# A change to a kernel

A Trainium2 kernel in Tile for eight cores. Each change is traced through the code before it is run; then its result is given, and at the end why.

## The inputs

From the reference program:

~~~python
D_MODEL = 1024
BATCH = 1
SEQ = 2048
DEPTH = 1
D_MIX = D_MODEL
D_RG = D_MIX // 2
D_ML = D_MIX - D_RG
RG_BLOCKS = 8
RG_BLOCK_DIM = D_RG // RG_BLOCKS
RG_C = 8.0
ML_HEADS = 4
ML_HEAD_DIM = D_ML // ML_HEADS
ML_CHUNK = 64
CONV_WIDTH = 4
D_FF = 4 * D_MODEL
EPS = 1e-6
SPLIT_SIZES = (D_RG, D_RG, D_ML, D_ML, D_ML, D_ML, ML_HEADS, ML_HEADS)
D_IN = sum(SPLIT_SIZES)
kernel_name = "hymba_rglru_mlstm_sandwich_layer"
_drawn_inputs = setup_float32
def setup_float32(seed: int = 0) -> dict:
    key = jax.random.key(0)
    ks = jax.random.split(key, 24)
    f32 = jnp.float32
    nrm = lambda k, shape, scale: jax.random.normal(k, shape, f32) * scale
    gain = lambda k, shape: 1.0 + 0.02 * jax.random.normal(k, shape, f32)
    u = jax.random.uniform(ks[9], (DEPTH, D_RG), f32, 0.9, 0.999)
    p = u ** (1.0 / RG_C)
    rg_lambda = jnp.log(p) - jnp.log1p(-p)
    ml_fgate_b = jnp.linspace(3.0, 6.0, ML_HEADS, dtype=f32)[None, :] + nrm(ks[13], (DEPTH, ML_HEADS), 0.1)
    return {
        "x": jax.random.normal(ks[0], (BATCH, SEQ, D_MODEL), f32),
        "pre_mix_gain": gain(ks[1], (DEPTH, D_MODEL)),
        "w_in": nrm(ks[2], (DEPTH, D_MODEL, D_IN), D_MODEL ** -0.5),
        "rg_conv_w": nrm(ks[3], (DEPTH, CONV_WIDTH, D_RG), CONV_WIDTH ** -0.5),
        "rg_conv_b": nrm(ks[4], (DEPTH, D_RG), 0.02),
        "rg_gate_r_w": nrm(ks[5], (DEPTH, RG_BLOCKS, RG_BLOCK_DIM, RG_BLOCK_DIM), RG_BLOCK_DIM ** -0.5),
        "rg_gate_r_b": nrm(ks[6], (DEPTH, D_RG), 0.02),
        "rg_gate_i_w": nrm(ks[7], (DEPTH, RG_BLOCKS, RG_BLOCK_DIM, RG_BLOCK_DIM), RG_BLOCK_DIM ** -0.5),
        "rg_gate_i_b": nrm(ks[8], (DEPTH, D_RG), 0.02),
        "rg_lambda": rg_lambda,
        "ml_conv_w": nrm(ks[10], (DEPTH, CONV_WIDTH, 2 * D_ML), CONV_WIDTH ** -0.5),
        "ml_conv_b": nrm(ks[11], (DEPTH, 2 * D_ML), 0.02),
        "ml_igate_b": nrm(ks[12], (DEPTH, ML_HEADS), 0.1),
        "ml_fgate_b": ml_fgate_b,
        "rg_out_gain": gain(ks[14], (DEPTH, D_RG)),
        "ml_out_gain": gain(ks[15], (DEPTH, D_ML)),
        "w_out": nrm(ks[16], (DEPTH, D_MIX, D_MODEL), D_MIX ** -0.5),
        "post_mix_gain": gain(ks[17], (DEPTH, D_MODEL)),
        "pre_mlp_gain": gain(ks[18], (DEPTH, D_MODEL)),
        "mlp_w_up": nrm(ks[19], (DEPTH, D_MODEL, D_FF), D_MODEL ** -0.5),
        "mlp_w_down": nrm(ks[20], (DEPTH, D_FF, D_MODEL), D_FF ** -0.5),
        "post_mlp_gain": gain(ks[21], (DEPTH, D_MODEL)),
    }
def setup_float32(seed=0):
    import zlib
    import numpy as np
    out = dict(_drawn_inputs(seed))
    spreads = {}
    factors = {'rg_gate_r_b': 8.0,
     'rg_gate_i_b': 8.0,
     'ml_conv_b': 6.159,
     'ml_igate_b': 200.0,
     'rg_out_gain': 94.843,
     'ml_out_gain': 83.651,
     'post_mix_gain': 10.297,
     'pre_mlp_gain': 41.835,
     'post_mlp_gain': 55.589}
    for name, (base, spread) in spreads.items():
        noise = np.random.default_rng([zlib.crc32(name.encode()), seed]).standard_normal(out[name].shape)
        drawn = base * np.exp(spread * noise) if base else spread * noise
        out[name] = __import__('jax').numpy.asarray(drawn.astype(out[name].dtype))
    for name, factor in factors.items():
        out[name] = (out[name] * factor).astype(out[name].dtype)
    return out
def setup_inputs():
    return {k: jnp.asarray(v).astype(jnp.bfloat16) for k, v in setup_float32(0).items()}
~~~

## The kernel

This version passes the check below. Parts that the changes do not touch are left out, as marked.

~~~python
from contextlib import ExitStack
import concourse.tile as tile
import concourse.bass as bass
from concourse import mybir
from concourse.replica_groups import get_cc_xor_peer_info
F32 = mybir.dt.float32
BF = mybir.dt.bfloat16
AF = mybir.ActivationFunctionType
OP = mybir.AluOpType
AX = mybir.AxisListType
NCORE = 8
T = 256
D = 1024
KT = 8
# ... lines 15 to 18 left out
LN_EPS = 1e-6
# ... lines 20 to 22 left out
def kernel(tc, ins, outs):
# ... lines 24 to 36 left out
    ):
        mx_guard = ExitStack()
        mx = mx_guard.enter_context(tc.sbuf_pool(name="mx", bufs=1))
        def pj(shape=(128, 512), dtype=F32, name="pj"):
            return ps.tile(list(shape), dtype, name=name, tag="pj", bufs=6)
        def tp(shape, dtype, name="tp"):
            return ps.tile(list(shape), dtype, name=name, tag="tp", bufs=2)
# ... lines 44 to 49 left out
        V, S, G_, PE = nc.vector, nc.scalar, nc.gpsimd, nc.tensor
# ... lines 51 to 54 left out
        call = mx.tile([128, 8, 516], BF, name="call")
        ste = mx.tile([8, 8, 128], F32, name="ste")
        cc_guard = ExitStack()
        cc = cc_guard.enter_context(
            tc.collective(replica_groups=GROUP, shared_outs=[sce[:], call[:], ste[:]], sems=3))
        s0, s1, s2 = cc.sems
        def gather(dst, src, sem):
            return cc.remote_dma_broadcast_einops(dst, src, remote_sem=sem, repeat="R p f -> S p R f")
# ... lines 63 to 70 left out
        w_out = ins["w_out"][0].rearrange("(k p) d -> p k d", p=128)
        w_up = ins["mlp_w_up"][0].rearrange("(k p) f -> p k f", p=128)
        w_dn = ins["mlp_w_down"][0].rearrange("(k p) d -> p k d", p=128)
        loads = []
        def load8(name, src, k, *deps):
            t = wpool.tile([128, 4096], BF, name=name, tag="w8k", bufs=NW)
            v = t[:].rearrange("p (k e) -> p k e", k=k)
            d = nc.sync.dma_start(out=v, in_=src)
            after(d, *loads[-2:-1], *deps)
            loads.append(d)
            return v
        def load_win(name, c0):
            return load8(name, w_in[:, :, c0:c0 + 512], KT)
        gbc = {}
        for nm in ("pre_mix_gain", "post_mix_gain", "pre_mlp_gain", "post_mlp_gain"):
            gbc[nm] = cpool.tile([128, D], BF, name="g_" + nm)
        mog = cpool.tile([128, 512], BF, name="mog")
        S.dma_start(out=gbc["pre_mix_gain"][:], in_=ins["pre_mix_gain"][0:1, :].to_broadcast([128, D]))
        wif8 = wpool.tile([128, KT, 8], BF, name="wif8")
        nc.sync.dma_start(out=wif8[:], in_=w_in[:, :, 3072:3080])
        w_rx = load_win("w_rx", 0)
        prm = [cpool.tile([64, 128], BF, name="prm0"), cpool.tile([32, 128], BF, name="prm1")]
        V.memset(prm[0][:], 0.0)
        V.memset(prm[1][:], 0.0)
        gw = cpool.tile([128, 4, 2, 128], BF, name="gw")
# ... lines 96 to 98 left out
        def prow(key, src, eng, part):
            n = src.shape[0]
            r = fill[part]
            eng.dma_start(out=prm[part][r:r + n, :], in_=src)
            rows[key] = r + 64 * part
            fill[part] += n
        prow("rcw", ins["rg_conv_w"][0].rearrange("w (t c) -> (w t) c", c=128), S, 0)
        prow("mcw", ins["ml_conv_w"][0].rearrange("w (t c) -> (w t) c", c=128), S, 0)
        eps0 = cpool.tile([128, 1], F32, name="eps0")
# ... lines 108 to 113 stand in the diff
                         fill=1.0, base=0, channel_multiplier=1)
        blk = cpool.tile([24, 3, 8], F32, name="blk")
        G_.memset(blk[:], 1.0)
        G_.affine_select(out=blk[:], in_=blk[:], pattern=[[-8, 3], [0, 8]], compare_op=OP.is_ge,
                         fill=0.0, base=0, channel_multiplier=1)
        G_.affine_select(out=blk[:], in_=blk[:], pattern=[[8, 3], [0, 8]], compare_op=OP.is_ge,
                         fill=0.0, base=7, channel_multiplier=-1)
        prow("gain", ins["pre_mix_gain"][0].rearrange("(k c) -> k c", c=128), G_, 0)
# ... lines 122 to 139 stand in the diff
        w_rg = load_win("w_rg", 512)
        w_o = load_win("w_o", 2560)
        tab = cpool.tile([128, 16], F32, name="tab")
        V.memset(tab[:, 0:8], 1.0)
        V.memset(tab[:, 8:16], 0.0)
        pm = cpool.tile([128, 8], F32, name="pm")
        V.tensor_copy(pm[:], tab[:, bass.ds(8 - pid_dve, 8)])
# ... lines 147 to 153 stand in the diff
        pwm = pj((128, 512), F32, "pwm")
        def heat(n):
            for i in range(n):
                PE.matmul(pwm[:], lhsT=h1[:, 0, 0:128], rhs=warm, start=True, stop=True)
        heat(10)
        def rstd_of(ss, n, name):
            p, f = ss.shape
            t = wk.tile([p, f], F32, name=name + "_l")
            S.activation(t[:], ss, AF.Sqrt, bias=epsd[:p, :], scale=1.0 / n)
            o = wk.tile([p, f], F32, name=name)
            V.reciprocal(o[:], t[:])
            return o
        uT = mx.tile([128, KT, TH], BF, name="uT")
        cp = cpool.tile([128, 96], F32, name="cp")
        cpb = cpool.tile([128, 64], BF, name="cpb")
        pp0 = tp((128, 64), BF, "pp0")
        PE.transpose(pp0[:], prm[0][:], ident[:64, :64])
        def P(key, i):
            c = rows[key] + i
            return cp[:, c:c + 1]
        def P4(key, n=4):
            return cp[:, rows[key]:rows[key] + n]
        ssqs, ssh = [wk.tile([128, 1], F32, name="ssq") for b in range(2)], wk.tile([24, 1], F32, name="ssh")
        rsl = [wk.tile([128, 1], F32, name="rsl") for b in range(2)]
        rshl = wk.tile([24, 1], F32, name="rshl")
        psh = pj((24, 1), F32, "psh")
        xgs = [wk.tile([128, D], BF, name="xg", tag="xg") for b in range(2)]
        pts = [tp((128, KT, 128), BF, "pt") for b in range(2)]
        sl = [slice(HALO + b * 128, HALO + (b + 1) * 128) for b in range(2)]
        def x_sq(b):
            S.activation(junk[:], xt[:, b, :], AF.Square, accum_out=ssqs[b][:])
# ... lines 185 to 220 left out
        def dgt(tag, name):
            return mx.tile([128, 16, 128], BF, name=name, tag=tag, bufs=1)
# ... lines 223 to 227 left out
        dgk, dgq, dgr = dgt("dg0", "dgk"), dgt("dg1", "dgq"), dgt("dg2", "dgr")
# ... lines 229 to 233 left out
        n8 = cpool.tile([128, 4], F32, name="n8")
        n8x = cpool.tile([128, 4], F32, name="n8x")
# ... lines 236 to 239 left out
            V.tensor_scalar(nbr[:], P4("rbr"), 0.5, None, OP.mult)
            V.tensor_scalar(nbi[:], P4("rbi"), 0.5, None, OP.mult)
# ... lines 242 to 247 left out
            V.tensor_scalar(hcb[:], P4("mcb", 8), 0.5, None, OP.mult)
# ... lines 249 to 255 left out
        identf = cpool.tile([128, 128], F32, name="identf")
# ... lines 257 to 260 left out
        G_.memset(bigm[:], 0.0)
        G_.affine_select(out=bigm[:], in_=bigm[:], pattern=[[1, 128]], compare_op=OP.is_ge,
                         fill=BIG, base=0, channel_multiplier=-1)
        dm = cpool.tile([4, 4, 9], F32, name="dm")
        G_.memset(dm[:], 0.0)
        G_.affine_select(out=dm[:], in_=dm[:], pattern=[[-1, 4], [0, 9]], compare_op=OP.not_equal,
                         fill=1.0, base=0, channel_multiplier=1)
        ones4 = cpool.tile([4, 128], F32, name="ones4")
        G_.memset(ones4[:], 1.0)
        vau = mx.tile([128, 2, 4, 129], BF, name="vau")
        G_.memset(vau[:, :, :, 128:129], 1.0)
        sel = cpool.tile([68, 4, 128], BF, name="sel")
        G_.memset(sel[:], 0.0)
        for j in range(3):
            G_.affine_select(out=sel[:], in_=sel[:], pattern=[[-1, 4], [0, 128]], compare_op=OP.not_equal,
                             fill=1.0, base=-32 * j, channel_multiplier=1)
        G3 = mx.tile([68, T], BF, name="G3")
        G_.memset(G3[:], 0.0)
        onesb = cpool.tile([128, 128], BF, name="onesb")
        G_.memset(onesb[:], 1.0)
        diag(G_, dgk, rows["mcw"], 8, 4, 8)
        Fn = mx.tile([4, T], F32, name="Fn")
        gg = mx.tile([4, T], F32, name="gg")
        Gl = mx.tile([4, T], F32, name="Gl")
        sc = mx.tile([4, 2], F32, name="sc")
        ngm = mx.tile([4, 1], F32, name="ngm")
        kwr = sp
        def gates_a():
            V.tensor_tensor_scan(Fn[:], sp[:], sp[:], 0.0, OP.add, OP.max)
            V.scalar_tensor_tensor(gg[:], pif[0:4, :], ifb[0:4, :], Fn[:], OP.add, OP.add)
# ... lines 291 to 300 stand in the diff
                PE.matmul(p[:], lhsT=w[:, k, t * 128:(t + 1) * 128], rhs=uT[:, k, :],
                          start=(k == 0), stop=(k == KT - 1))
            return p
        def evac(p, eng):
            u = wk.tile([128, TH], BF, name="cu", bufs=3)
            if eng is S:
                S.copy(u[:], p[:])
            else:
                eng.tensor_copy(u[:], p[:])
            return u
        def dconv(u, t, dg):
            y = pj((128, T), F32, "py")
            for w_ in range(4):
                PE.matmul(y[:], lhsT=dg[:, 4 * t + w_, :], rhs=u[:, w_:w_ + T], start=(w_ == 0), stop=(w_ == 3))
            return y
        kT = mx.tile([128, 4, T], BF, name="kT")
        qT = mx.tile([128, 4, T], BF, name="qT")
        st = mx.tile([128, 4, 2], F32, name="st")
        aa = mx.tile([128, 4, T], F32, name="aa")
        ix = mx.tile([128, 4, T], F32, name="ix")
        a2 = mx.tile([128, 4, T], F32, name="a2")
        rsum = mx.tile([128, 4], F32, name="rsum")
        def rg_post(t, y):
            xc = wk.tile([128, T], BF, name="xc", tag="t512", bufs=4)
            S.activation(xc[:], y[:], AF.Identity, bias=P("rcb", t))
            return xc
        def rg_gate_mm(t, xc):
            p = pj((128, 2, T), F32, "pg")
            for g in range(2):
                PE.matmul(p[:, g, :], lhsT=gw[:, t, g, :], rhs=xc[:], start=True, stop=True)
            return p
        def rg_gate_post(t, p, xc):
            er = wk.tile([128, T], F32, name="er", tag="t1k", bufs=4)
            S.activation(er[:], p[:, 0, :], AF.Tanh, bias=nbr[:, t:t + 1], scale=0.5, accum_out=rsum[:, t:t + 1])
            ei = wk.tile([128, T], F32, name="ei", tag="t1k", bufs=4)
            S.activation(ei[:], p[:, 1, :], AF.Tanh, bias=nbi[:, t:t + 1], scale=0.5)
            S.activation(aa[:, t, :], er[:], AF.Exp, bias=n8[:, t:t + 1], scale=n8[:, t:t + 1])
            G_.tensor_tensor(a2[:, t, :], aa[:, t, :], aa[:, t, :], OP.mult)
# ... lines 339 to 348 stand in the diff
            y = pj((128, T), F32, "py")
            for w_ in range(4):
                PE.matmul(y[:], lhsT=dg[:, 4 * t + w_, :], rhs=u[:, w_:w_ + T], start=(w_ == 0), stop=(w_ == 3))
            return y, hcb[:, b0 + t:b0 + t + 1]
        def silu(dst, t, y):
            py, bias = y
            yb = wk.tile([128, T], BF, name="yb", tag="t512", bufs=4)
            S.activation(yb[:], py[:], AF.Identity, bias=bias)
            e = wk.tile([128, T], F32, name="e", tag="t1k", bufs=4)
            S.activation(e[:], yb[:], AF.Tanh)
            V.scalar_tensor_tensor(dst[:, t, :], e[:], 1.0, yb[:], OP.add, OP.mult)
        p0 = mm_ch(w_rx, 0)
        params_b()
        u0 = evac(p0, V)
        p1 = mm_ch(w_rx, 1)
        u1 = evac(p1, V)
        y0 = dconv(u0, 0, dgr)
        x0 = rg_post(0, y0)
        p2 = mm_ch(w_rx, 2)
        u2 = evac(p2, V)
        gates_a()
        y1 = dconv(u1, 1, dgr)
        x1 = rg_post(1, y1)
        g0 = rg_gate_mm(0, x0)
# ... lines 373 to 379 stand in the diff
        rg_gate_post(1, g1, x1)
        diag(G_, dgq, rows["mcw"], 8, 0, 2)
        pk0 = mm_ch(w_k, 0)
        uk0 = evac(pk0, V)
        y3 = dconv(u3, 3, dgr)
        x3 = rg_post(3, y3)
        g2 = rg_gate_mm(2, x2)
        rg_gate_post(2, g2, x2)
        S.activation(kwr[:], gg[:], AF.Exp, bias=ngm[:])
        pk1 = mm_ch(w_k, 1)
        uk1 = evac(pk1, V)
        yk0 = qk_conv(uk0, 0, dgk, 4)
        g3 = rg_gate_mm(3, x3)
# ... lines 393 to 400 stand in the diff
        silu(kT, 1, yk1)
        ptk = tp((128, 4, 4), F32, "ptk")
        for b in range(2):
            PE.transpose(ptk[:, b, :], kwr[:, b * 128:(b + 1) * 128], identf[:4, :4])
            PE.transpose(ptk[:, 2 + b, :], gg[:, b * 128:(b + 1) * 128], identf[:4, :4])
        gt = mx.tile([128, 4, 4], F32, name="gt")
        V.tensor_copy(gt[:], ptk[:])
        def gtok(b, h):
            return gt[:, 2 + b, h:h + 1]
# ... lines 410 to 412 left out
        V.tensor_tensor_scan(cum[:], ones4[:, :8], Fm[:], 0.0, OP.mult, OP.add)
        pk3 = mm_ch(w_k, 3)
        uk3 = evac(pk3, V)
        yk2 = qk_conv(uk2, 2, dgk, 4)
        silu(kT, 2, yk2)
        Dm = mx.tile([4, 8], F32, name="Dm")
        V.tensor_tensor(Dm[:], Fm[:], cum[:], OP.subtract)
        V.tensor_scalar(Dm[:], Dm[:], cum[:, 7:8], None, OP.add)
        tm = mx.tile([4, 8], F32, name="tm")
        V.tensor_tensor(tm[:], Dm[:], sce[:, :, 1], OP.add)
        mb = mx.tile([4, 8], F32, name="mb")
        V.tensor_scalar(mb[:], pm[:4, :], -1.0, BIG, OP.add, OP.mult)
        V.tensor_tensor(tm[:], tm[:], mb[:], OP.add)
        wr = mx.tile([4, 9], F32, name="wr")
        mi = wr[:, 8:9]
        mx8 = mx.tile([4, 1], F32, name="mx8")
        V.tensor_reduce(mx8[:], tm[:], AX.X, OP.max)
        V.tensor_tensor(mi, mx8[:], cum[:, 7:8], OP.max)
        nmi = mx.tile([4, 1], F32, name="nmi")
        V.tensor_scalar(nmi[:], mi, -1.0, None, OP.mult)
# ... lines 433 to 494 stand in the diff
            pG = pj((128, T), F32, "pG")
            PE.matmul(pG[:], lhsT=sel[:, h, :], rhs=G3[:], start=True, stop=True)
            return pG
        def att_s(h):
            pS = pj((128, 384), F32, "pS")
            PE.matmul(pS[:, 0:T], lhsT=kT[:, h, 0:128], rhs=qT[:, h, :], start=True, stop=True)
            PE.matmul(pS[:, T:384], lhsT=kT[:, h, 128:T], rhs=qT[:, h, 128:T], start=True, stop=True)
            return pS
        def att_p(h, pG):
            w1 = wk.tile([128, T], BF, name="w1", tag="t512", bufs=4)
            arg = wk.tile([128, 384], F32, name="arg")
            ar3 = arg[:].rearrange("p (a s) -> p a s", a=3)[:, 0:3:2, :]
            V.scalar_tensor_tensor(arg[:, 0:128], pG[:, 0:128], gtok(0, h), bigm[:], OP.subtract, OP.add)
            V.scalar_tensor_tensor(arg[:, 256:384], pG[:, 128:256], gtok(1, h), bigm[:], OP.subtract, OP.add)
            S.activation(w1[:], pG[:], AF.Exp, bias=wB[:, h, 8:9], scale=-1.0)
            S.activation(arg[:, 128:256], pG[:, 128:256], AF.Exp, bias=gtok(0, h), scale=-1.0)
            S.activation(ar3, ar3, AF.Exp, scale=-1.0)
# ... lines 512 to 518 stand in the diff
            p = pj((128, 2, T), F32, "pgt")
            for i in range(2):
                t = 2 * t2 + i
                for k in range(KT):
# ... lines 523 to 573 stand in the diff
        am = mx.tile([128, 4, 8], F32, name="am")
        hm_ = mx.tile([128, 4, 8], F32, name="hm_")
        psv = psr[:].rearrange("p c (t s) -> p t c s", s=2)
        pmb = pm[:].unsqueeze(1).to_broadcast([128, 4, 8])
        V.tensor_scalar(am[:], psv[:, :, :, 0], -1.0, None, OP.add)
        V.tensor_tensor(hm_[:], psv[:, :, :, 1], pmb, OP.mult)
        V.tensor_tensor(am[:], am[:], pmb, OP.mult)
        V.tensor_scalar(am[:], am[:], 1.0, None, OP.add)
        V.memset(am[:, :, 0:1], 0.0)
# ... lines 583 to 607 stand in the diff
            for i in range(2):
                h = hp * 2 + i
                for c in range(8):
# ... lines 611 to 637 stand in the diff
                pn = pj((128, 2, 129), F32, "pn")
                for i in range(2):
                    h = hp * 2 + i
                    offs = [128 * b] + ([256] if b == 1 else [])
                    for jb, off in enumerate(offs):
                        PE.matmul(pn[:, i, :], lhsT=SP[h][:, off:off + 128],
                                  rhs=vau[:, jb, h, :], start=(jb == 0), stop=False)
                    PE.matmul(pn[:, i, :], lhsT=qs[:, h, b * 128:(b + 1) * 128], rhs=cin[:, h, :],
                              start=False, stop=True)
                pns.append(pn)
            return pns
        def ml_post(b, pns):
            den = wk.tile([128, 4], F32, name="den")
            hmt = wk.tile([128, 4, 128], F32, name="hmt")
            nss = wk.tile([128, 4], F32, name="nss")
            for hp in range(2):
                S.activation(den[:, 2 * hp:2 * hp + 2], pns[hp][:, :, 128], AF.Abs)
            V.tensor_tensor(den[:], den[:], flt[:, b, :], OP.max)
            V.reciprocal(den[:], den[:])
            for h in range(4):
                V.scalar_tensor_tensor(hmt[:, h, :], pns[h // 2][:, h % 2, 0:128], den[:, h:h + 1],
                                       so[:, b, h * 128:(h + 1) * 128], OP.mult, OP.mult)
                S.activation(junk[:, 0:128], hmt[:, h, :], AF.Square, accum_out=nss[:, h:h + 1])
# ... lines 661 to 668 stand in the diff
                                       OP.mult, OP.mult)
            return ym
        def ml_tr(b, ym):
            pt = tp((128, 4, 128), BF, "pty")
            for h in range(4):
                PE.transpose(pt[:, h, :], ym[:, h, :], ident[:])
            S.copy(yT[:, 4:6, b * 128:(b + 1) * 128], pt[:, 0:2, :])
            V.tensor_copy(yT[:, 6:8, b * 128:(b + 1) * 128], pt[:, 2:4, :])
        vT = apool.tile([128, KT, T], BF, name="vT")
        ep2 = [cpool.tile([128, 1], F32, name="ep2_%d" % b) for b in range(2)]
        pos = {}
        def op_mm(b, half):
            for n in range(2):
                if half == 0:
                    pos[b, n] = pj((128, 512), F32, "po")
                for k in range(4 * half, 4 * half + 4):
                    PE.matmul(pos[b, n][:], lhsT=yT[:, k, b * 128:(b + 1) * 128], rhs=wo[n][:, k, :],
                              start=(k == 0), stop=(k == KT - 1))
        def vnorm(b):
            p2 = [pos[b, 0], pos[b, 1]]
            ss = wk.tile([128, 2], F32, name="ss2")
            for n in range(2):
                S.activation(junk[:, n * 512:(n + 1) * 512], p2[n][:], AF.Square, accum_out=ss[:, n:n + 1])
# ... lines 692 to 699 stand in the diff
                tt = wk.tile([128, 512], BF, name="sandt", tag="b1k")
                V.scalar_tensor_tensor(tt[:], p2[n][:], rs[:], gbc["post_mix_gain"][:, c], OP.mult, OP.mult)
                V.tensor_tensor(h1[:, b, c], tt[:], xt[:, b, c], OP.add)
                V.tensor_tensor(vb[:, c], h1[:, b, c], gbc["pre_mlp_gain"][:, c], OP.mult)
            return vb
        def vtr(b, vb):
            for n in range(2):
                pt = tp((128, 4, 128), BF, "ptv")
                for k in range(4):
                    PE.transpose(pt[:, k, :], vb[:, (4 * n + k) * 128:(4 * n + k + 1) * 128], ident[:])
# ... lines 710 to 716 stand in the diff
        ml_tr(0, ym0)
        hm1 = ml_post(1, pn1)
        op_mm(0, 1)
        ym1 = ml_norm(1, *hm1)
        op_mm(1, 0)
        vb0 = vnorm(0)
        ml_tr(1, ym1)
# ... lines 724 to 727 left out
        ml = stack.enter_context(tc.sbuf_pool(name="ml", bufs=1, reuse_waits="tile"))
        ffT = ml.tile([128, 32, T], BF, name="ffT")
        def up(p, f2, lo, hi):
            for i in range(2):
                f = 2 * f2 + i
                for k in range(KT):
                    PE.matmul(p[:, i, lo:hi], lhsT=wup[f // 4][:, k, (f % 4) * 128:(f % 4 + 1) * 128],
                              rhs=vT[:, k, lo:hi], start=(k == 0), stop=(k == KT - 1))
        def relu2(p, f2):
            rl = wk.tile([128, 2, T], BF, name="rl")
# ... lines 738 to 740 left out
        pua = [pj((128, 2, T), F32, "pu") for f2 in range(NA)]
# ... lines 742 to 748 left out
        for b in range(2):
            ssq = wk.tile([128, 1], F32, name="ssq3")
            S.activation(junk[:], h1[:, b, :], AF.Square, accum_out=ssq[:])
            V.tensor_scalar(ep2[b][:], ssq[:], 1.0 / D, LN_EPS, OP.mult, OP.add)
            V.tensor_tensor(ep2[b][:], ep2[b][:], ep2[b][:], OP.mult)
            V.tensor_scalar(ep2[b][:], ep2[b][:], LN_EPS, None, OP.mult)
        for f2 in range(NA, 16):
            p = pj((128, 2, T), F32, "pu")
            up(p, f2, 0, T)
            relu2(p, f2)
# ... lines 759 to 767 stand in the diff
                ob = obs[b]
                ss = wk.tile([128, 2], F32, name="ss2")
                tt = wk.tile([128, D], BF, name="tt", tag="xg")
                ps2 = []
                for n in range(2):
                    c = slice(n * 512, (n + 1) * 512)
                    p = pj()
                    for f in range(32):
                        PE.matmul(p[:], lhsT=ffT[:, f, b * 128:(b + 1) * 128],
                                  rhs=wdn[f // 4][:, f % 4, c], start=(f == 0), stop=(f == 31))
                    S.activation(junk[:, c], p[:], AF.Square, scale=float(D ** -0.5), accum_out=ss[:, n:n + 1])
                    V.tensor_tensor(tt[:, c], p[:], gbc["post_mlp_gain"][:, c], OP.mult)
                    if n == 0:
                        V.tensor_tensor(ss[:, 0:1], ss[:, 0:1], ep2[b][:], OP.add)
                rs = wk.tile([128, 1], F32, name="rs2")
                S.activation(rs[:], ss[:, 1:2], AF.Sqrt, bias=ss[:, 0:1])
                V.reciprocal(rs[:], rs[:])
                for n in range(2):
                    c = slice(n * 512, (n + 1) * 512)
                    V.scalar_tensor_tensor(ob[:, c], tt[:, c], rs[:], h1[:, b, c], OP.mult, OP.add)
                for arm in tc.SwitchCoreId([mybir.EngineType.Pool, mybir.EngineType.SP], n=128):
                    rank = arm.logical % 8
                    if rank:
                        peer = get_cc_xor_peer_info(arm.logical, rank)
                        fc.remote_dma(every[b][:, rank - 1, :], ob[:], remote_sem=fc.sems[b],
                                      pid=peer.peer_pid, routing_id=peer.peer_routing_id,
                                      dma_engine_mask=peer.peer_dma_mask)
                    else:
# ... lines 796 to 799 left out
                        fc.wait_inc(fc.sems[b], total, acquire=[every[b][:]])
                        nc.sync.dma_start(out=ov[:, 1:8, b, :], in_=every[b][:])
~~~

## The check

Each version is built for the chip and then run in the instruction-level simulator with its race detector on. The run must end, and the outputs must be finite and agree with the reference within bounds. A version can fail by a data race, a semaphore race, a deadlock, NaN or inf, wrong values, a read of memory that it has not written, or a refusal by the build. The simulator fills memory that was never written with NaN and refuses most reads of bytes that still belong to an earlier tile. Tile gives a tile its slot at its first write; tiles of one tag take their slots in the order in which the code first writes them, while other ready work may be reordered; a deadlock over slots is found when the kernel is built.

## Change 1, to the kernel above

~~~diff
--- before.py
+++ after.py
@@ -108,6 +108,8 @@
         V.memset(eps0[:], 1.0)
         tch = cpool.tile([128, 1], F32, name="tch")
         S.activation(tch[:], eps0[:], AF.Sqrt)
+        prow("mcb", ins["ml_conv_b"][0].rearrange("(t c) -> t c", c=128), S, 1)
+        prow("lam", ins["rg_lambda"][0].rearrange("(t c) -> t c", c=128), S, 1)
         ident = cpool.tile([128, 128], BF, name="ident")
         G_.memset(ident[:], 0.0)
         G_.affine_select(out=ident[:], in_=ident[:], pattern=[[-1, 128]], compare_op=OP.not_equal,
@@ -122,18 +124,16 @@
         prow("rcb", ins["rg_conv_b"][0].rearrange("(t c) -> t c", c=128), G_, 0)
         ifb_b = cpool.tile([36, 1], BF, name="ifb_b")
         G_.dma_start(out=ifb_b[32:36, :], in_=ins["ml_fgate_b"][0].rearrange("(h o) -> h o", o=1))
+        prow("rbr", ins["rg_gate_r_b"][0].rearrange("(t c) -> t c", c=128), G_, 1)
+        prow("rbi", ins["rg_gate_i_b"][0].rearrange("(t c) -> t c", c=128), G_, 1)
         gwd = []
         for gi, nm in enumerate(("rg_gate_r_w", "rg_gate_i_w")):
             src = ins[nm][0].rearrange("(t two) i j -> two i t j", two=2)
             for half in range(2):
                 gwd.append(G_.dma_start(
                     out=gw[half * 64:(half + 1) * 64, :, gi, half * 64:(half + 1) * 64], in_=src[half]))
-        prow("lam", ins["rg_lambda"][0].rearrange("(t c) -> t c", c=128), G_, 1)
-        prow("rbr", ins["rg_gate_r_b"][0].rearrange("(t c) -> t c", c=128), G_, 1)
-        prow("rbi", ins["rg_gate_i_b"][0].rearrange("(t c) -> t c", c=128), G_, 1)
         prow("rog", ins["rg_out_gain"][0].rearrange("(t c) -> t c", c=128), G_, 1)
         G_.dma_start(out=ifb_b[0:4, :], in_=ins["ml_igate_b"][0].rearrange("(h o) -> h o", o=1))
-        prow("mcb", ins["ml_conv_b"][0].rearrange("(t c) -> t c", c=128), G_, 1)
         w_k = load8("w_k", w_in[:, :, 1536:2048], KT, gwd[3])
         w_v = load_win("w_v", 2048)
         w_q = load_win("w_q", 1024)
@@ -147,7 +147,7 @@
         epsd = cpool.tile([128, 1], F32, name="epsd")
         V.memset(epsd[:], LN_EPS)
         onepe = cpool.tile([128, 1], F32, name="onepe")
-        V.memset(onepe[:], 1.0 + 2.0 ** -23)
+        V.memset(onepe[:], 0.25 * (1.0 + 2.0 ** -23))
         wif = wpool.tile([128, KT, 36], BF, name="wif")
         V.memset(wif[:], 0.0)
         junk = apool.tile([128, D], BF, name="junk")
@@ -291,10 +291,11 @@
         def gates_b():
             V.tensor_tensor_scan(Gl[:], gg[:], gg[:], -3.0e38, OP.max, OP.max)
             V.tensor_scalar(sc[:, 0:1], Fn[:, T - 1:T], -1.0, None, OP.mult)
-            V.tensor_copy(sc[:, 1:2], Gl[:, T - 1:T])
+            scd = V.tensor_copy(sc[:, 1:2], Gl[:, T - 1:T])
             V.tensor_scalar(ngm[:], sc[:, 1:2], -1.0, None, OP.mult)
             inc = gather(sce[:], sc[:], s0)
             cc.wait_inc(s0, inc, acquire=[sce[:]])
+            return scd
         def mm_ch(w, t, name="pc"):
             p = pj((128, TH), F32, name)
             for k in range(KT):
@@ -339,10 +340,10 @@
             V.scalar_tensor_tensor(ix[:, t, :], ei[:], 1.0, xc[:], OP.add, OP.mult)
         def rg_sqrt(t2):
             s2_ = slice(2 * t2, 2 * t2 + 2)
-            S.activation(a2[:, s2_, :], a2[:, s2_, :], AF.Sqrt, bias=onepe[:], scale=-1.0)
+            S.activation(a2[:, s2_, :], a2[:, s2_, :], AF.Sqrt, bias=onepe[:], scale=-0.25)
+            for t in range(2 * t2, 2 * t2 + 2):
+                G_.tensor_tensor(ix[:, t, :], ix[:, t, :], a2[:, t, :], OP.mult)
         def rg_scan(t2):
-            s2_ = slice(2 * t2, 2 * t2 + 2)
-            V.scalar_tensor_tensor(ix[:, s2_, :], ix[:, s2_, :], 0.5, a2[:, s2_, :], OP.mult, OP.mult)
             for t in range(2 * t2, 2 * t2 + 2):
                 V.tensor_tensor_scan(a2[:, t, :], aa[:, t, :], ix[:, t, :], 0.0, OP.mult, OP.add)
         def qk_conv(u, t, dg, b0):
@@ -373,7 +374,7 @@
         rg_gate_post(0, g0, x0)
         p3 = mm_ch(w_rx, 3)
         u3 = evac(p3, V)
-        gates_b()
+        scd = gates_b()
         y2 = dconv(u2, 2, dgr)
         x2 = rg_post(2, y2)
         g1 = rg_gate_mm(1, x1)
@@ -393,8 +394,9 @@
         rg_gate_post(3, g3, x3)
         diag(G_, dgq, rows["mcw"], 8, 2, 4)
         silu(kT, 0, yk0)
-        for t in range(4):
-            S.activation(st[:, t, 0:1], rsum[:, t:t + 1], AF.Exp, bias=n8x[:, t:t + 1], scale=n8[:, t:t + 1])
+        V.tensor_tensor(rsum[:], rsum[:], n8[:], OP.mult)
+        V.tensor_tensor(rsum[:], rsum[:], n8x[:], OP.add)
+        S.activation(st[:, :, 0], rsum[:], AF.Exp)
         pk2 = mm_ch(w_k, 2)
         uk2 = evac(pk2, V)
         yk1 = qk_conv(uk1, 1, dgk, 4)
@@ -433,62 +435,12 @@
         G = mx.tile([4, T], F32, name="G")
         gr = mx.tile([4, T], F32, name="gr")
         V.tensor_scalar(G[:], Gl[:], mi, None, OP.max)
-        V.tensor_copy(G3[0:4, :], G[:])
-        V.tensor_tensor(gr[:], G[:], G3[0:4, :], OP.subtract)
-        V.tensor_copy(G3[32:36, :], gr[:])
-        V.tensor_tensor(G3[64:68, :], gr[:], G3[32:36, :], OP.subtract)
-        ms = Gl
-        V.tensor_tensor(ms[:], Fn[:], G[:], OP.subtract)
-        S.activation(wr[:, 0:8], tm[:], AF.Exp, bias=nmi[:])
-        fl = Gl
-        S.activation(fl[:], ms[:], AF.Exp)
         def mm_tok(w, b):
             p = pj()
             for k in range(KT):
                 PE.matmul(p[:], lhsT=uT[:, k, HALO + b * 128:HALO + (b + 1) * 128], rhs=w[:, k, :],
                           start=(k == 0), stop=(k == KT - 1))
             return p
-        pv0 = mm_tok(w_v, 0)
-        S.copy(vau[:, 0, :, 0:128], pv0[:].rearrange("p (h e) -> p h e", h=4))
-        yk3 = qk_conv(uk3, 3, dgk, 4)
-        silu(kT, 3, yk3)
-        pv1 = mm_tok(w_v, 1)
-        S.copy(vau[:, 1, :, 0:128], pv1[:].rearrange("p (h e) -> p h e", h=4))
-        rg_sqrt(0)
-        rg_sqrt(1)
-        kw = mx.tile([128, 2, 4, 128], BF, name="kw")
-        for b in range(2):
-            pt = tp((128, 4, 128), BF, "ptkk")
-            for h in range(4):
-                PE.transpose(pt[:, h, :], kT[:, h, b * 128:(b + 1) * 128], ident[:])
-            V.tensor_tensor(kw[:, b, :, :], pt[:], gt[:, b, :].unsqueeze(2).to_broadcast([128, 4, 128]), OP.mult)
-        wx = mx.tile([4, 4, 9], F32, name="wx")
-        V.tensor_tensor(wx[:], dm[:], wr[:].unsqueeze(1).to_broadcast([4, 4, 9]), OP.mult)
-        pq0 = mm_ch(w_q, 0)
-        uq0 = evac(pq0, V)
-        pw = tp((128, 36), F32, "pw")
-        PE.matmul(pw[:], lhsT=ones4[:], rhs=wx[:].rearrange("p a b -> p (a b)"), start=True, stop=True)
-        cloc = mx.tile([128, 4, 129], BF, name="cloc")
-        for hp in range(2):
-            p = pj((128, 2, 129), F32, "pcl")
-            for i in range(2):
-                h = hp * 2 + i
-                for b in range(2):
-                    PE.matmul(p[:, i, :], lhsT=kw[:, b, h, :], rhs=vau[:, b, h, :],
-                              start=(b == 0), stop=(b == 1))
-            V.tensor_copy(cloc[:, 2 * hp:2 * hp + 2, :], p[:])
-        inc = gather(call[:], cloc[:].rearrange("p h e -> p (h e)"), s1)
-        cc.wait_inc(s1, inc, acquire=[call[:]])
-        rg_scan(0)
-        rg_scan(1)
-        V.tensor_copy(st[:, :, 1], a2[:, :, T - 1])
-        wB = mx.tile([128, 4, 9], F32, name="wB")
-        V.tensor_copy(wB[:], pw[:].rearrange("p (a b) -> p a b", a=4))
-        pfl = tp((128, 2, 4), F32, "pfl")
-        for b in range(2):
-            PE.transpose(pfl[:, b, :], fl[:, b * 128:(b + 1) * 128], identf[:4, :4])
-        flt = mx.tile([128, 2, 4], F32, name="flt")
-        sent = V.tensor_scalar(flt[:], pfl[:], float(128 ** 0.5), None, OP.mult)
         qs = mx.tile([128, 4, T], BF, name="qs")
         SP = [mx.tile([128, 384], BF, name="SP%d" % h) for h in range(4)]
         def att_g(h):
@@ -512,7 +464,7 @@
             return w1, arg
         def att_f(h, pS, w1, arg):
             V.tensor_tensor(SP[h][:], pS[:], arg[:], OP.mult)
-            V.tensor_tensor(qs[:, h, :], qT[:, h, :], w1[:], OP.mult)
+            G_.tensor_tensor(qs[:, h, :], qT[:, h, :], w1[:], OP.mult)
         gel = mx.tile([128, 4, T], BF, name="gel")
         so = mx.tile([128, 2, 512], BF, name="so")
         def gate_mm(t2):
@@ -523,51 +475,115 @@
                     PE.matmul(p[:, i, :], lhsT=w_rg[:, k, t * 128:(t + 1) * 128], rhs=uT[:, k, HALO:],
                               start=(k == 0), stop=(k == KT - 1))
             return p
+        def dg_c(h):
+            G_.tensor_tensor(dgC[h // 2][:, (h % 2) * 8:(h % 2) * 8 + 8, :],
+                             ident[:].unsqueeze(1).to_broadcast([128, 8, 128]),
+                             wB[:, h, 0:8].unsqueeze(2).to_broadcast([128, 8, 128]), OP.mult)
+        def o_gate(b):
+            po = mm_tok(w_o, b)
+            S.activation(so[:, b, :], po[:], AF.Tanh, scale=0.5)
+            G_.tensor_scalar(so[:, b, :], so[:, b, :], 0.5, 0.5, OP.mult, OP.add)
+        pv0 = mm_tok(w_v, 0)
+        yk3 = qk_conv(uk3, 3, dgk, 4)
+        silu(kT, 3, yk3)
+        S.activation(wr[:, 0:8], tm[:], AF.Exp, bias=nmi[:])
+        S.copy(vau[:, 0, :, 0:128], pv0[:].rearrange("p (h e) -> p h e", h=4))
+        pv1 = mm_tok(w_v, 1)
+        S.copy(vau[:, 1, :, 0:128], pv1[:].rearrange("p (h e) -> p h e", h=4))
+        wx = mx.tile([4, 4, 9], F32, name="wx")
+        V.tensor_tensor(wx[:], dm[:], wr[:].unsqueeze(1).to_broadcast([4, 4, 9]), OP.mult)
+        rg_sqrt(0)
+        rg_sqrt(1)
+        kw = mx.tile([128, 2, 4, 128], BF, name="kw")
+        for b in range(2):
+            pt = tp((128, 4, 128), BF, "ptkk")
+            for h in range(4):
+                PE.transpose(pt[:, h, :], kT[:, h, b * 128:(b + 1) * 128], ident[:])
+            V.tensor_tensor(kw[:, b, :, :], pt[:], gt[:, b, :].unsqueeze(2).to_broadcast([128, 4, 128]), OP.mult)
+        pq0 = mm_ch(w_q, 0)
+        uq0 = evac(pq0, V)
+        V.tensor_copy(G3[0:4, :], G[:])
+        V.tensor_tensor(gr[:], G[:], G3[0:4, :], OP.subtract)
+        V.tensor_copy(G3[32:36, :], gr[:])
+        V.tensor_tensor(G3[64:68, :], gr[:], G3[32:36, :], OP.subtract)
+        pw = tp((128, 36), F32, "pw")
+        PE.matmul(pw[:], lhsT=ones4[:], rhs=wx[:].rearrange("p a b -> p (a b)"), start=True, stop=True)
+        cloc = mx.tile([128, 4, 129], BF, name="cloc")
+        for hp in range(2):
+            p = pj((128, 2, 129), F32, "pcl")
+            for i in range(2):
+                h = hp * 2 + i
+                for b in range(2):
+                    PE.matmul(p[:, i, :], lhsT=kw[:, b, h, :], rhs=vau[:, b, h, :],
+                              start=(b == 0), stop=(b == 1))
+            sent = V.tensor_copy(cloc[:, 2 * hp:2 * hp + 2, :], p[:])
+        inc = gather(call[:], cloc[:].rearrange("p h e -> p (h e)"), s1)
+        cc.wait_inc(s1, inc, acquire=[call[:]])
+        wB = mx.tile([128, 4, 9], F32, name="wB")
+        V.tensor_copy(wB[:], pw[:].rearrange("p (a b) -> p a b", a=4))
+        dgC = [dgt("dg0", "dgC0"), dgt("dg1", "dgC1")]
+        wo = [load8("wo%d" % n, w_out[:, :, n * 512:(n + 1) * 512], KT, scd) for n in range(2)]
+        for nm in ("post_mix_gain", "pre_mlp_gain", "post_mlp_gain"):
+            nc.sync.dma_start(out=gbc[nm][:], in_=ins[nm][0:1, :].to_broadcast([128, D]))
+        nc.sync.dma_start(out=mog[:], in_=ins["ml_out_gain"][0:1, :].to_broadcast([128, 512]))
+        wup = [load8("wup%d" % j, w_up[:, :, j * 512:(j + 1) * 512], KT) for j in range(2)]
         pq1 = mm_ch(w_q, 1)
-        uq1 = evac(pq1, S)
+        uq1 = evac(pq1, V)
         yq0 = qk_conv(uq0, 0, dgq, 0)
-        silu(qT, 0, yq0)
         pG0 = att_g(0)
         f0 = att_p(0, pG0)
+        silu(qT, 0, yq0)
+        rg_scan(0)
+        dg_c(0)
         pq2 = mm_ch(w_q, 2)
-        uq2 = evac(pq2, S)
+        uq2 = evac(pq2, V)
         yq1 = qk_conv(uq1, 1, dgq, 0)
+        pG1 = att_g(1)
         silu(qT, 1, yq1)
+        pg0 = gate_mm(0)
+        pS0 = att_s(0)
+        att_f(0, pS0, *f0)
+        f1 = att_p(1, pG1)
+        rg_scan(1)
+        V.tensor_copy(st[:, :, 1], a2[:, :, T - 1])
+        dg_c(1)
+        pq3 = mm_ch(w_q, 3)
+        uq3 = evac(pq3, V)
+        yq2 = qk_conv(uq2, 2, dgq, 0)
+        pG2 = att_g(2)
+        silu(qT, 2, yq2)
         pst = tp((8, 128), F32, "pst")
         PE.transpose(pst[:], st[:].rearrange("p t s -> p (t s)"), identf[:])
         stt = mx.tile([8, 128], F32, name="stt")
         V.tensor_copy(stt[:], pst[:])
         inc = gather(ste[:], stt[:], s2)
         cc.wait_inc(s2, inc, acquire=[ste[:]])
-        pS0 = att_s(0)
-        pG1 = att_g(1)
-        att_f(0, pS0, *f0)
-        f1 = att_p(1, pG1)
-        pq3 = mm_ch(w_q, 3)
-        uq3 = evac(pq3, S)
-        yq2 = qk_conv(uq2, 2, dgq, 0)
-        silu(qT, 2, yq2)
         pS1 = att_s(1)
-        pG2 = att_g(2)
         att_f(1, pS1, *f1)
         f2_ = att_p(2, pG2)
-        pg0 = gate_mm(0)
+        dg_c(2)
+        o_gate(0)
         yq3 = qk_conv(uq3, 3, dgq, 0)
+        pG3 = att_g(3)
         silu(qT, 3, yq3)
         pS2 = att_s(2)
-        pG3 = att_g(3)
         att_f(2, pS2, *f2_)
         f3 = att_p(3, pG3)
-        dgC = [dgt("dg0", "dgC0"), dgt("dg1", "dgC1")]
-        for h in range(4):
-            G_.tensor_tensor(dgC[h // 2][:, (h % 2) * 8:(h % 2) * 8 + 8, :],
-                             ident[:].unsqueeze(1).to_broadcast([128, 8, 128]),
-                             wB[:, h, 0:8].unsqueeze(2).to_broadcast([128, 8, 128]), OP.mult)
+        dg_c(3)
+        ms = Gl
+        V.tensor_tensor(ms[:], Fn[:], G[:], OP.subtract)
+        fl = Gl
+        S.activation(fl[:], ms[:], AF.Exp)
         pg1 = gate_mm(1)
         pS3 = att_s(3)
         att_f(3, pS3, *f3)
         S.activation(gel[:, 0:2, :], pg0[:], AF.Gelu_apprx_tanh)
         S.activation(gel[:, 2:4, :], pg1[:], AF.Gelu_apprx_tanh)
+        pfl = tp((128, 2, 4), F32, "pfl")
+        for b in range(2):
+            PE.transpose(pfl[:, b, :], fl[:, b * 128:(b + 1) * 128], identf[:4, :4])
+        flt = mx.tile([128, 2, 4], F32, name="flt")
+        V.tensor_scalar(flt[:], pfl[:], float(128 ** 0.5), None, OP.mult)
         psr = tp((128, 8, 8), F32, "psr")
         for c in range(8):
             PE.transpose(psr[:, c, :], ste[:, c, :], identf[:8, :8])
@@ -583,25 +599,6 @@
         hs = mx.tile([128, 32], F32, name="hs")
         V.tensor_tensor_scan(hs[:], am[:].rearrange("p t c -> p (t c)"), hm_[:].rearrange("p t c -> p (t c)"),
                              0.0, OP.mult, OP.add)
-        po0 = mm_tok(w_o, 0)
-        S.activation(so[:, 0, :], po0[:], AF.Tanh, scale=0.5)
-        G_.tensor_scalar(so[:, 0, :], so[:, 0, :], 0.5, 0.5, OP.mult, OP.add)
-        def o_gate1():
-            po1 = mm_tok(w_o, 1)
-            S.activation(so[:, 1, :], po1[:], AF.Tanh, scale=0.5)
-            G_.tensor_scalar(so[:, 1, :], so[:, 1, :], 0.5, 0.5, OP.mult, OP.add)
-            S.activation(tch[:], eps0[:], AF.Sqrt)
-        yT = apool.tile([128, 8, T], BF, name="yT")
-        yg = kw[:].rearrange("p b h e -> p (b h e)").rearrange("p (t s) -> p t s", t=4)
-        sqs = []
-        for t in range(4):
-            V.tensor_tensor_scan(a2[:, t, :], aa[:, t, :], ix[:, t, :], hs[:, t * 8 + 7:t * 8 + 8], OP.mult, OP.add)
-        for t in range(4):
-            V.tensor_tensor(yg[:, t, :], a2[:, t, :], gel[:, t, :], OP.mult)
-            sq = wk.tile([128, T], BF, name="sq", tag="t512", bufs=4)
-            S.activation(sq[:], yg[:, t, :], AF.Square)
-            G_.tensor_scalar(yT[:, t, :], yg[:, t, :], P("rog", t), None, OP.mult)
-            sqs.append(sq)
         cin = mx.tile([128, 4, 129], BF, name="cin")
         for hp in range(2):
             p = pj((128, 2, 129), F32, "pci")
@@ -611,27 +608,34 @@
                     PE.matmul(p[:, i, :], lhsT=dgC[h // 2][:, (h % 2) * 8 + c, :],
                               rhs=call[:, c, h * 129:(h + 1) * 129], start=(c == 0), stop=(c == 7))
             S.copy(cin[:, 2 * hp:2 * hp + 2, :], p[:])
-        o_gate1()
-        pss = tp((128, 2), F32, "pss")
-        for b in range(2):
-            for t in range(4):
-                PE.matmul(pss[:, b:b + 1], lhsT=sqs[t][:, b * 128:(b + 1) * 128], rhs=onesb[:, 0:1],
-                          start=(t == 0), stop=(t == 3))
-        inv = cpool.tile([128, 2], F32, name="inv")
-        epb = cpool.tile([128, 2], F32, name="epb")
-        ivn = cpool.tile([128, 2], F32, name="ivn")
-        ive = cpool.tile([128, 2], F32, name="ive")
-        V.tensor_scalar(inv[:], pss[:], 1.0 / 512, LN_EPS, OP.mult, OP.add)
-        V.tensor_scalar(epb[:], inv[:], LN_EPS, None, OP.mult)
-        V.reciprocal(inv[:], inv[:])
-        V.tensor_scalar(ivn[:], inv[:], 1.0 / 128, None, OP.mult)
-        V.tensor_scalar(ive[:], inv[:], LN_EPS, None, OP.mult)
-        wo = [load8("wo%d" % n, w_out[:, :, n * 512:(n + 1) * 512], KT, sent) for n in range(2)]
-        for nm in ("post_mix_gain", "pre_mlp_gain", "post_mlp_gain"):
-            nc.sync.dma_start(out=gbc[nm][:], in_=ins[nm][0:1, :].to_broadcast([128, D]))
-        nc.sync.dma_start(out=mog[:], in_=ins["ml_out_gain"][0:1, :].to_broadcast([128, 512]))
-        wup = [load8("wup%d" % j, w_up[:, :, j * 512:(j + 1) * 512], KT) for j in range(8)]
+        yT = apool.tile([128, 8, T], BF, name="yT")
+        yg = kw[:].rearrange("p b h e -> p (b h e)").rearrange("p (t s) -> p t s", t=4)
+        sqs = []
+        for t in range(4):
+            V.tensor_tensor_scan(a2[:, t, :], aa[:, t, :], ix[:, t, :], hs[:, t * 8 + 7:t * 8 + 8], OP.mult, OP.add)
+            V.tensor_tensor(yg[:, t, :], a2[:, t, :], gel[:, t, :], OP.mult)
+            sq = wk.tile([128, T], BF, name="sq", tag="t512", bufs=4)
+            S.activation(sq[:], yg[:, t, :], AF.Square)
+            S.activation(yT[:, t, :], yg[:, t, :], AF.Identity, scale=P("rog", t))
+            sqs.append(sq)
+        wup += [load8("wup%d" % j, w_up[:, :, j * 512:(j + 1) * 512], KT, sent) for j in range(2, 8)]
         wdn = [load8("wdn%d" % j, w_dn[:, j * 4:(j + 1) * 4, :], 4) for j in range(8)]
+        def rg_norm():
+            pss = tp((128, 2), F32, "pss")
+            for b in range(2):
+                for t in range(4):
+                    PE.matmul(pss[:, b:b + 1], lhsT=sqs[t][:, b * 128:(b + 1) * 128], rhs=onesb[:, 0:1],
+                              start=(t == 0), stop=(t == 3))
+            inv = cpool.tile([128, 2], F32, name="inv")
+            epb = cpool.tile([128, 2], F32, name="epb")
+            ivn = cpool.tile([128, 2], F32, name="ivn")
+            ive = cpool.tile([128, 2], F32, name="ive")
+            V.tensor_scalar(inv[:], pss[:], 1.0 / 512, LN_EPS, OP.mult, OP.add)
+            V.tensor_scalar(epb[:], inv[:], LN_EPS, None, OP.mult)
+            V.reciprocal(inv[:], inv[:])
+            V.tensor_scalar(ivn[:], inv[:], 1.0 / 128, None, OP.mult)
+            V.tensor_scalar(ive[:], inv[:], LN_EPS, None, OP.mult)
+            return inv, epb, ivn, ive
         def ml_mm(b):
             pns = []
             for hp in range(2):
@@ -661,8 +665,8 @@
             return hmt, nss
         def ml_norm(b, hmt, nss):
             rm = wk.tile([128, 4], F32, name="rm")
-            S.activation(rm[:], nss[:], AF.Sqrt, bias=ive[:, b:b + 1], scale=ivn[:, b:b + 1])
-            V.reciprocal(rm[:], rm[:])
+            V.tensor_scalar(rm[:], nss[:], ivn[:, b:b + 1], ive[:, b:b + 1], OP.mult, OP.add)
+            G_.tensor_scalar(rm[:], rm[:], -0.5, None, OP.pow)
             ym = wk.tile([128, 4, 128], BF, name="ym", tag="b1k")
             for h in range(4):
                 V.scalar_tensor_tensor(ym[:, h, :], hmt[:, h, :], rm[:, h:h + 1], mog[:, h * 128:(h + 1) * 128],
@@ -692,8 +696,8 @@
             s1_ = wk.tile([128, 1], F32, name="s1_")
             V.tensor_tensor(s1_[:], ss[:, 0:1], ss[:, 1:2], OP.add)
             rs = wk.tile([128, 1], F32, name="rs2")
-            S.activation(rs[:], s1_[:], AF.Sqrt, bias=epb[:, b:b + 1], scale=1.0 / D)
-            V.reciprocal(rs[:], rs[:])
+            V.tensor_scalar(rs[:], s1_[:], 1.0 / D, epb[:, b:b + 1], OP.mult, OP.add)
+            G_.tensor_scalar(rs[:], rs[:], -0.5, None, OP.pow)
             vb = wk.tile([128, D], BF, name="vb", tag="xg")
             for n in range(2):
                 c = slice(n * 512, (n + 1) * 512)
@@ -710,7 +714,9 @@
                 S.copy(vT[:, 4 * n:4 * n + 2, b * 128:(b + 1) * 128], pt[:, 0:2, :])
                 V.tensor_copy(vT[:, 4 * n + 2:4 * n + 4, b * 128:(b + 1) * 128], pt[:, 2:4, :])
         pn0 = ml_mm(0)
+        inv, epb, ivn, ive = rg_norm()
         hm0 = ml_post(0, pn0)
+        o_gate(1)
         pn1 = ml_mm(1)
         ym0 = ml_norm(0, *hm0)
         op_mm(0, 0)
@@ -759,9 +765,6 @@
         ov = out[0].rearrange("(c b p) d -> p c b d", c=8, b=2)
         every = [ml.tile([128, 7, D], BF, name="every%d" % b) for b in range(2)]
         obs = [ml.tile([128, D], BF, name="ob%d" % b) for b in range(2)]
-        for b in range(2):
-            for q in range(7):
-                G_.memset(every[b][:, q, :], 0.0)
         with tc.collective(replica_groups=GROUP, shared_outs=[every[0][:], every[1][:]], sems=2) as fc:
             fc.wait_entry_barrier(synchronizes=[every[0][:], every[1][:]])
             for b in range(2):
~~~

### Trace

1. Hunks in order.
- `mcb` and `lam` rows move to the Scalar DMA queue; `rbr` and `rbi` go ahead of the `gw` loads. These touch `prm[1]`.
- `onepe` becomes 0.25·(1+2^-23).
- `gates_b` returns `scd`.
- `rg_sqrt` uses scale -0.25 and multiplies into `ix` on GpSimd; `rg_scan` loses its multiply.
- `rsum` is affine-transformed on Vector, followed by one Exp into `st[:, :, 0]`.
- The G3, v, kw, cloc and wB blocks are reordered; `fl`/`flt` come later; `qs` moves to GpSimd.
- `dg_c` and `o_gate` become functions; weight loads and gains are issued earlier; tags `pj`, `tp` and `t512` see a new order.
- The `yT` scale moves to Scalar; `rg_norm` becomes a function called after `ml_mm(0)`.
- Two Sqrt/reciprocal pairs become GpSimd `pow`.
- `o_gate(1)` comes later, and the memsets of `every` go.

2. Parameter rows. `prm[1]` has 32 rows. The new fill is mcb 0–7, lam 8–11, rbr 12–15, rbi 16–19, rog 20–23, so 24 rows. `rows[key] = r + 64 * part` follows the fill, and `P4("mcb", 8)` reads columns 64–71, all mcb. `V.memset(prm[1][:], 0.0)` stands before the DMAs. The printed readers look rows up by key.

3. RG arithmetic. The old value was 0.5·ix·sqrt(c − a²) with c = 1+2^-23. The new one is ix·sqrt(0.25c − 0.25a²), which is equal, and scaling by a power of two does not change the sign of the argument. `a2` is read by the GpSimd multiply in `rg_sqrt` before `rg_scan` overwrites it. The final scan with `hs` reads the same multiplied `ix`, as it did before. The old st was exp(n8·rsum+n8x); now `rsum` is multiplied by `n8` and added to `n8x`, both [128,4], after `rg_gate_post(3, ...)` wrote the last column. Both agree.

4. `Gl` reuse. `G` reads `Gl` early; `ms = Gl` is written after `dg_c(3)`, and `fl` then exponentiates in place. No printed reader wants the old `Gl` in between. `flt` is written before `ml_post`. `wr[:, 8:9]` is mi and `wr[:, 0:8]` is written before `wx`. `G3` gets rows 0:4, 32:36 and 64:68 before `att_g(0)`; the other rows are zero from its memset.

5. Can tag `dg1` deadlock? `dg_c(2)` is the first write of `dgC[1]`, whose tag has one buffer, while `qk_conv(uq3, 3, dgq, 0)` still reads `dgq` later in code. So `dg_c(2)` waits for the `yq3` matmuls. These need `uq3` (Vector copy), `dgq` (filled earlier by `diag`) and a `pj` slot.
The `pj` order around it is pg0, pS0, pq3, yq2, pG2, pS1, po, yq3. Only `pg0` is held long. pq3 leaves by Vector, yq2 and pG2 by Scalar and Vector, pS1 by `V.tensor_tensor(SP[h]...)`, po by Tanh. None needs the Pool work behind `dg_c(2)`. The w1 tile of `att_f(1)` is read by GpSimd before `dg_c(2)` in code. Even a Pool queue stopped at `dg_c(2)` therefore lets `yq3` run, and the edge has no return path.
For `dg0`, `dg_c(0)` follows the last `dgk` reader, yk3.

6. Remaining `pj`, six slots. pg0 and pg1 are both live until the Gelus, with pS3 as a third. Later there are two pn tiles, released by `ml_post(0)`, then po, two pn1 and two pos tiles; po leaves by Tanh. When the second pair of pos tiles comes, `ml_post(1)` has freed pn1, so four are live.
`tp`, two slots: ptkk, ptkk, pw, pst, pfl, psr, pss each have a prompt Vector reader. `pw` is copied to `wB` without waiting for any later `tp` tile.

7. `t512`, four slots. The order is w1_0, yb, yb, w1_1, yb, w1_2, yb, w1_3, then four `sq`. w1_0 is released by `att_f(0)`, which needs qT0, and that needs only the first yb. At w1_2, w1_1 is already behind `att_f(1)`. The four `sq` tiles live until `rg_norm`, and no `t512` tile is first written in between. The loops close without a fifth live tile.

8. Weights. The order is w_rx, w_k, w_v, w_q, w_rg, w_o, wo0, wo1, wup0–7, wdn0–7. `NW` is left out. Does the late `o_gate(1)` block? Its reader of `w_o` needs `uT` and a `pj` slot and no wup or wdn tile; the load taking that slot waits for it. PE work ahead of it, `ml_mm(0)`, also needs none. `scd` and `sent` exist before their uses; `sent` is the copy with hp=1.

9. Exchanges. `s0`, `s1`, `s2` each keep one `gather` and one `wait_inc` with its own `inc`. The ste send carries local values only, and every core sends it before it must receive `ste`. `dg_c` reads `wB` and `ident`, not a gathered tile. `cin` reads `call` after its acquire.

10. Closures and operands. `ml_norm` and `vnorm` read `ivn`, `ive`, `epb` at call time, after `inv, epb, ivn, ive = rg_norm()`. `so[:, 1]` is written by `o_gate(1)` before `ml_post(1)`. Vector may take two [P,1] scalars of one dtype by the Trainium skill's page "VectorE: DVE Perf Modes"; `ivn` and `ive` are both fp32. GpSimd operands `qs`, `qT`, `w1`, `ix`, `a2`, `so`, `rm`, `rs` are all in SBUF, as the page "PSUM — Partial Sum Buffer" demands. Is `OP.pow` accepted on GpSimd? The Trainium skill does not say; the arguments are positive, and (x)^-0.5 equals the old reciprocal of Sqrt. This stays a residual risk.

11. The `every` memsets. Rank runs 1..7 and writes slices 0..6, so all seven are filled by peers before `fc.wait_inc(..., acquire=[every[b][:]])`, and the output DMA reads after it. Never-written bytes do not remain. What about the old mx owners of those bytes? The memsets carried that reuse wait. Now `fc.wait_entry_barrier(synchronizes=[every[0][:], every[1][:]])` is the first statement naming the tiles, ahead of every `fc.remote_dma` in the code. `call` and `ste` also enter `shared_outs` with no local write between `mx.tile` and the collective, but they have no earlier owner there. The barrier names exactly the buffers to hand over; how the builder attaches the reuse wait is not shown.

12. The arithmetic is preserved, slot orders have no cycle, and names are defined. The riskiest new access is the peers' write into never-locally-written `every`; next is GpSimd `pow`. A pass is forecast.

Verdict before the run: it passes the check (chance of passing: 75 in 100).

### Result

The version was refused by the build.

~~~text
AssertionError: tensor_scalar on nc.gpsimd: op0=pow and op1=bypass must each be one of bypass, add, subtract, mult, max, min, is_equal, is_gt, is_ge, is_le, is_lt, the Pool engine's TENSOR_SCALAR op set (neuron-cc: NCC_IXCG966 "Instruction engine check failed (Pool)"; a bit-vector op pair is a Vector-engine-only form there, NCC_IBIR766). not_equal and the bit-vector ops run on nc.vector.tensor_scalar; divide, pow, mod and abs_max on neither engine's tensor_scalar
~~~

## Trying a fix

The message says that tensor_scalar on nc.gpsimd refuses op0=pow; op1=bypass is allowed there. The change added the refused form twice: `G_.tensor_scalar(rm[:], rm[:], -0.5, None, OP.pow)` in `ml_norm` and the same call on `rs` in `vnorm`. `ml_norm(0, *hm0)` is traced before `vnorm(0)`, so the `rm` line sets the refusal off, and `rs` would be next. The message also bars pow from Vector's tensor_scalar, so moving the call there is no cure. The repair has to form x to the power -0.5 with supported operations at both places. A Sqrt activation followed by `V.reciprocal` does so and keeps the new Vector multiply-and-add lines.

~~~diff
--- before.py
+++ after.py
@@ -667,5 +667,6 @@
             rm = wk.tile([128, 4], F32, name="rm")
             V.tensor_scalar(rm[:], nss[:], ivn[:, b:b + 1], ive[:, b:b + 1], OP.mult, OP.add)
-            G_.tensor_scalar(rm[:], rm[:], -0.5, None, OP.pow)
+            S.activation(rm[:], rm[:], AF.Sqrt)
+            V.reciprocal(rm[:], rm[:])
             ym = wk.tile([128, 4, 128], BF, name="ym", tag="b1k")
             for h in range(4):
@@ -698,5 +699,6 @@
             rs = wk.tile([128, 1], F32, name="rs2")
             V.tensor_scalar(rs[:], s1_[:], 1.0 / D, epb[:, b:b + 1], OP.mult, OP.add)
-            G_.tensor_scalar(rs[:], rs[:], -0.5, None, OP.pow)
+            S.activation(rs[:], rs[:], AF.Sqrt)
+            V.reciprocal(rs[:], rs[:])
             vb = wk.tile([128, D], BF, name="vb", tag="xg")
             for n in range(2):
~~~

No pow remains, and Sqrt without a bias and the Vector reciprocal both occur in the version that passed. The arguments are positive, no tile is added and no slot order moves. The `vnorm` multiply-and-add, an immediate with a pointer scalar, has not yet been traced. The larger risk is a fault hidden so far: `every` without its memsets, or a slot wait in the reordered blocks. A pass is somewhat more likely than not. Chance of passing: 62 in 100.

The patched version passed the check.

The run confirms that the refusal is gone and that the Vector multiply-and-add lines build, the mixed immediate and pointer form in `vnorm` included; the patched version was not run on a chip. The patch cures the fault. It gives up the two powers on GpSimd: each Sqrt is back on Scalar and each reciprocal on Vector. Neither hunk was tested alone. No printed line holds another pow.

## Why change 1 failed

The rule that decides the case comes from the message: both ops of a `tensor_scalar` on `nc.gpsimd` must be in a closed list, which lacks pow. The builder asserts while the kernel is traced; slots, semaphores and values play no part. Before the change these lines were safe because the root was a Scalar `AF.Sqrt` activation, with scale and bias folded in, and the inverse a `V.reciprocal`; no Pool op was involved.

On a chip. The build refuses this version, so no program exists and nothing reaches a chip.

The trace in hindsight. Step 10 went wrong. It asked "Is `OP.pow` accepted on GpSimd?", then moved to the positive arguments and left the question as "a residual risk". Legality of the op was set aside for correctness of its value, and step 12 ranked it below the `every` handover while forecasting a pass. The printed code gave a warning short of proof: the other GpSimd `tensor_scalar` calls use mult and add, no printed line of the passing kernel uses pow, and this was the only new ALU op among the change's printed lines, in two places. The closed list itself is only in the message.

Step 6's count of the late `pj` slots holds: when `op_mm(1, 0)` asks for its two tiles, `ml_post(1, pn1)` stands before it and frees pn1, so four `pos` tiles are live. Step 11's worry about `every` was no fault for the check: the patched version also lacks the memsets, keeps `wait_entry_barrier(synchronizes=...)` and passed. Step 11 is wrong on one detail with no bearing on the refusal: it calls the barrier the first statement that names these tiles, but `shared_outs=[every[0][:], every[1][:]]` names them one line earlier.

To carry over. When a change moves arithmetic to the Pool engine with an ALU op that the kernel did not use there before, check the op against what that engine's instruction form accepts, apart from memory and value, and weigh an unanswered question about it as a leading risk.
